# Early half-loads of two late expert-weight chunks into dead halves of the mixer arena, with the sum-of-squares scratch moved

A Trainium2 kernel in raw Bass, reviewed for correctness before it was run.

## The reference

~~~python
import math
import jax, jax.numpy as jnp
from jax import lax
import numpy as np
D_MODEL = 1024
BATCH = 1
SEQ = 256
DEPTH = 2
HEAD_DIM = 64
SWA_HEADS = 6
SWA_KV_HEADS = 2
SWA_WINDOW = 128
SWA_BLOCK = 128
SSD_HEADS = 6
SSD_HEAD_DIM = 64
SSD_D_INNER = SSD_HEADS * SSD_HEAD_DIM
SSD_GROUPS = 2
SSD_STATE = 64
SSD_CONV = 5
SSD_CHUNK = 128
DIFF_HEADS = 4
DIFF_QK_DIM = 32
DIFF_V_DIM = 2 * DIFF_QK_DIM
DIFF_Q_BLOCK = 128
N_ALIBI_HEADS = SWA_HEADS + DIFF_HEADS
A_Q_DIM = SWA_HEADS * HEAD_DIM
A_KV_DIM = SWA_KV_HEADS * HEAD_DIM
SSD_BC_DIM = SSD_GROUPS * SSD_STATE
SSD_CONV_DIM = SSD_D_INNER + 2 * SSD_BC_DIM
SSD_DT_DIM = 2 * SSD_HEADS
DIFF_QK_WIDTH = DIFF_HEADS * 2 * DIFF_QK_DIM
DIFF_V_WIDTH = DIFF_HEADS * DIFF_V_DIM
D_IN = A_Q_DIM + 2 * A_KV_DIM + SSD_D_INNER + SSD_CONV_DIM + SSD_DT_DIM + 2 * DIFF_QK_WIDTH + DIFF_V_WIDTH
D_MIX = A_Q_DIM + SSD_D_INNER + DIFF_V_WIDTH
N_EXPERT_GROUPS = 4
EXPERTS_PER_GROUP = 8
N_EXPERTS = N_EXPERT_GROUPS * EXPERTS_PER_GROUP
EXPERT_TOP_K = 2
D_FF_EXPERT = 512
NORM_EPS = 1e-6
kernel_name = 'hymba_style_hybrid_encoder_hmoe'
def rms_norm(x, w):
    xf = x.astype(jnp.float32)
    y = xf * lax.rsqrt(jnp.mean(xf * xf, axis=-1, keepdims=True) + NORM_EPS)
    return (y * w.astype(jnp.float32)).astype(x.dtype)
def alibi_slopes():
    return jnp.exp2(-8.0 * jnp.arange(1, N_ALIBI_HEADS + 1, dtype=jnp.float32) / N_ALIBI_HEADS)
def windowed_gqa_sink(q, k, v, sink, slopes):
    b, s = q.shape[0], q.shape[1]
    nb = s // SWA_BLOCK
    rep = SWA_HEADS // SWA_KV_HEADS
    f32 = jnp.float32
    qb = q.reshape(b, nb, SWA_BLOCK, SWA_KV_HEADS, rep, HEAD_DIM)
    pad = ((0, 0), (SWA_BLOCK, SWA_BLOCK), (0, 0), (0, 0))
    kp = jnp.pad(k, pad).reshape(b, nb + 2, SWA_BLOCK, SWA_KV_HEADS, HEAD_DIM)
    vp = jnp.pad(v, pad).reshape(b, nb + 2, SWA_BLOCK, SWA_KV_HEADS, HEAD_DIM)
    def band(t):
        return jnp.concatenate([t[:, :-2], t[:, 1:-1], t[:, 2:]], axis=2)
    kb, vb = band(kp), band(vp)
    scores = jnp.einsum('bnqgrd,bnkgd->bngrqk', qb, kb).astype(f32) * (HEAD_DIM ** -0.5)
    qi = jnp.arange(SWA_BLOCK)[:, None]
    kj = jnp.arange(3 * SWA_BLOCK)[None, :]
    rel = qi - kj + SWA_BLOCK
    kpos = jnp.arange(nb)[:, None] * SWA_BLOCK - SWA_BLOCK + jnp.arange(3 * SWA_BLOCK)[None, :]
    valid = (jnp.abs(rel) <= SWA_WINDOW)[None] & ((kpos >= 0) & (kpos < s))[:, None, :]
    bias = -slopes.astype(f32).reshape(SWA_KV_HEADS, rep)[:, :, None, None] * jnp.abs(rel).astype(f32)
    scores = jnp.where(valid[None, :, None, None], scores + bias[None, None], -jnp.inf)
    sink_l = sink.astype(f32).reshape(1, 1, SWA_KV_HEADS, rep, 1, 1)
    m = jnp.maximum(jnp.max(scores, axis=-1, keepdims=True), sink_l)
    p = jnp.exp(scores - m)
    denom = jnp.sum(p, axis=-1, keepdims=True) + jnp.exp(sink_l - m)
    probs = (p / denom).astype(v.dtype)
    out = jnp.einsum('bngrqk,bnkgd->bnqgrd', probs, vb)
    return out.reshape(b, s, SWA_HEADS * HEAD_DIM)
def diff_attention(q, k, v, lam_params, subln_w, slopes, lambda_init):
    b, s = q.shape[0], q.shape[1]
    nb = s // DIFF_Q_BLOCK
    f32 = jnp.float32
    lp = lam_params.astype(f32)
    lam = jnp.exp(jnp.sum(lp[0] * lp[1])) - jnp.exp(jnp.sum(lp[2] * lp[3])) + lambda_init
    qb = jnp.moveaxis(q.reshape(b, nb, DIFF_Q_BLOCK, DIFF_HEADS, 2, DIFF_QK_DIM), 1, 0)
    kpos = jnp.arange(s)
    sl = slopes.astype(f32)[None, :, None, None, None]
    def block(args):
        n, qn = args
        sc = jnp.einsum('bqhmd,bkhmd->bhmqk', qn, k).astype(f32) * (DIFF_QK_DIM ** -0.5)
        qpos = n * DIFF_Q_BLOCK + jnp.arange(DIFF_Q_BLOCK)
        dist = jnp.abs(qpos[:, None] - kpos[None, :]).astype(f32)
        a = jax.nn.softmax(sc - sl * dist, axis=-1)
        attn = (a[:, :, 0] - lam * a[:, :, 1]).astype(v.dtype)
        return jnp.einsum('bhqk,bkhd->bqhd', attn, v)
    out = lax.map(block, (jnp.arange(nb), qb))
    out = jnp.moveaxis(out, 0, 1).reshape(b, s, DIFF_HEADS, DIFF_V_DIM)
    out = rms_norm(out, subln_w) * (1.0 - lambda_init)
    return out.reshape(b, s, DIFF_HEADS * DIFF_V_DIM)
def ssd_chunked(x, dt, a, bm, cm):
    b, s, h, p = x.shape
    nc = s // SSD_CHUNK
    rep = h // SSD_GROUPS
    f32 = jnp.float32
    xdt = (x.astype(f32) * dt[..., None]).reshape(b, nc, SSD_CHUNK, h, p)
    da = jnp.cumsum((dt * a).reshape(b, nc, SSD_CHUNK, h), axis=2)
    bh = jnp.repeat(bm.astype(f32), rep, axis=2).reshape(b, nc, SSD_CHUNK, h, SSD_STATE)
    ch = jnp.repeat(cm.astype(f32), rep, axis=2).reshape(b, nc, SSD_CHUNK, h, SSD_STATE)
    lower = jnp.tril(jnp.ones((SSD_CHUNK, SSD_CHUNK), dtype=bool))[None, None, :, :, None]
    seg = da[:, :, :, None, :] - da[:, :, None, :, :]
    decay = jnp.exp(jnp.where(lower, seg, -jnp.inf))
    y_diag = jnp.einsum('bclsh,bcshp->bclhp', jnp.einsum('bclhn,bcshn->bclsh', ch, bh) * decay, xdt)
    to_end = jnp.exp(da[:, :, -1:, :] - da)
    states = jnp.einsum('bclhn,bclhp->bchpn', bh * to_end[..., None], xdt)
    chunk_decay = jnp.exp(da[:, :, -1, :])
    def step(carry, inp):
        st, dec = inp
        return carry * dec[:, :, None, None] + st, carry
    init = jnp.zeros((b, h, p, SSD_STATE), f32)
    _, prev = lax.scan(step, init, (jnp.moveaxis(states, 1, 0), jnp.moveaxis(chunk_decay, 1, 0)))
    prev = jnp.moveaxis(prev, 0, 1)
    y_off = jnp.einsum('bclhn,bchpn->bclhp', ch * jnp.exp(da)[..., None], prev)
    return (y_diag + y_off).reshape(b, s, h, p).astype(x.dtype)
def ssd_mixer(z, xbc, dt_raw, conv_w, conv_b, dt_bias, a_log, d_skip, norm_w):
    b, s = z.shape[0], z.shape[1]
    f32 = jnp.float32
    half = SSD_CONV // 2
    xbc = lax.conv_general_dilated(xbc, conv_w[:, None, :], window_strides=(1,), padding=[(half, half)],
                                   dimension_numbers=('NWC', 'WIO', 'NWC'), feature_group_count=SSD_CONV_DIM)
    xbc = jax.nn.silu(xbc + conv_b)
    xs, bm, cm = jnp.split(xbc, [SSD_D_INNER, SSD_D_INNER + SSD_BC_DIM], axis=-1)
    xs = xs.reshape(b, s, SSD_HEADS, SSD_HEAD_DIM)
    bm = bm.reshape(b, s, SSD_GROUPS, SSD_STATE)
    cm = cm.reshape(b, s, SSD_GROUPS, SSD_STATE)
    dt = jax.nn.softplus(dt_raw.astype(f32).reshape(b, s, 2, SSD_HEADS) + dt_bias.astype(f32))
    a = -jnp.exp(a_log.astype(f32))
    y_fwd = ssd_chunked(xs, dt[:, :, 0], a[0], bm, cm)
    def flip(t):
        return jnp.flip(t, axis=1)
    y_bwd = flip(ssd_chunked(flip(xs), flip(dt[:, :, 1]), a[1], flip(bm), flip(cm)))
    y = y_fwd + y_bwd + d_skip[:, None] * xs
    y = y.reshape(b, s, SSD_D_INNER) * jax.nn.silu(z)
    return rms_norm(y, norm_w)
def hierarchical_moe(h, w_rg, b_rg, w_re, b_re, w_gate, w_up, w_down):
    b, s, d = h.shape
    f32 = jnp.float32
    t = h.reshape(b * s, d)
    g_logits = (t @ w_rg + b_rg).astype(f32)
    g_sel = jnp.argmax(g_logits, axis=-1)
    g_gate = jnp.take_along_axis(jax.nn.softmax(g_logits, axis=-1), g_sel[:, None], axis=-1)
    e_logits = (t @ w_re + b_re).astype(f32).reshape(-1, N_EXPERT_GROUPS, EXPERTS_PER_GROUP)
    e_in = jnp.take_along_axis(e_logits, g_sel[:, None, None], axis=1)[:, 0]
    top_p, top_i = lax.top_k(jax.nn.softmax(e_in, axis=-1), EXPERT_TOP_K)
    combine = g_gate * top_p / jnp.sum(top_p, axis=-1, keepdims=True)
    expert_id = g_sel[:, None] * EXPERTS_PER_GROUP + top_i
    weights = jnp.sum(jax.nn.one_hot(expert_id, N_EXPERTS, dtype=f32) * combine[..., None], axis=1)
    weights = weights.astype(t.dtype)
    out = jnp.zeros_like(t)
    for gi in range(N_EXPERT_GROUPS):
        sl = slice(gi * EXPERTS_PER_GROUP, (gi + 1) * EXPERTS_PER_GROUP)
        hg = jnp.einsum('td,edf->tef', t, w_gate[sl])
        hu = jnp.einsum('td,edf->tef', t, w_up[sl])
        act = jax.nn.silu(hg) * hu * weights[:, sl, None]
        out = out + jnp.einsum('tef,efd->td', act, w_down[sl])
    return out.reshape(b, s, d)
def setup_inputs(seed: int = 0) -> dict:
    key = jax.random.key(seed)
    ks = jax.random.split(key, 24)
    f32 = jnp.float32
    def nrm(k, shape, scale):
        return jax.random.normal(k, shape, f32) * scale
    def gain(k, shape):
        return 1.0 + 0.02 * jax.random.normal(k, shape, f32)
    dt0 = jnp.exp(jax.random.uniform(ks[7], (DEPTH, 2, SSD_HEADS), f32, math.log(1e-3), math.log(1e-1)))
    return {
        'x': nrm(ks[0], (BATCH, SEQ, D_MODEL), 1.0),
        'attn_norm_w': gain(ks[1], (DEPTH, D_MODEL)),
        'w_in': nrm(ks[2], (DEPTH, D_MODEL, D_IN), D_MODEL ** -0.5),
        'swa_sink': nrm(ks[3], (DEPTH, SWA_HEADS), 0.5),
        'ssd_conv_w': nrm(ks[4], (DEPTH, SSD_CONV, SSD_CONV_DIM), SSD_CONV ** -0.5),
        'ssd_conv_b': nrm(ks[5], (DEPTH, SSD_CONV_DIM), 0.02),
        'ssd_dt_bias': dt0 + jnp.log(-jnp.expm1(-dt0)),
        'ssd_a_log': jnp.log(jax.random.uniform(ks[8], (DEPTH, 2, SSD_HEADS), f32, 1.0, 16.0)),
        'ssd_d': gain(ks[9], (DEPTH, SSD_HEADS)),
        'ssd_norm_w': gain(ks[10], (DEPTH, SSD_D_INNER)),
        'diff_lambda': nrm(ks[11], (DEPTH, 4, DIFF_QK_DIM), 0.1),
        'diff_subln_w': gain(ks[12], (DEPTH, DIFF_V_DIM)),
        'w_out': nrm(ks[13], (DEPTH, D_MIX, D_MODEL), D_MIX ** -0.5),
        'ffn_norm_w': gain(ks[14], (DEPTH, D_MODEL)),
        'w_router_group': nrm(ks[15], (DEPTH, D_MODEL, N_EXPERT_GROUPS), D_MODEL ** -0.5),
        'b_router_group': nrm(ks[16], (DEPTH, N_EXPERT_GROUPS), 0.01),
        'w_router_expert': nrm(ks[17], (DEPTH, D_MODEL, N_EXPERTS), D_MODEL ** -0.5),
        'b_router_expert': nrm(ks[18], (DEPTH, N_EXPERTS), 0.01),
        'w_gate': nrm(ks[19], (DEPTH, N_EXPERTS, D_MODEL, D_FF_EXPERT), D_MODEL ** -0.5),
        'w_up': nrm(ks[20], (DEPTH, N_EXPERTS, D_MODEL, D_FF_EXPERT), D_MODEL ** -0.5),
        'w_down': nrm(ks[21], (DEPTH, N_EXPERTS, D_FF_EXPERT, D_MODEL), D_FF_EXPERT ** -0.5),
        'final_norm_w': gain(ks[22], (D_MODEL,)),
    }
def reference(x, attn_norm_w, w_in, swa_sink, ssd_conv_w, ssd_conv_b, ssd_dt_bias, ssd_a_log, ssd_d,
              ssd_norm_w, diff_lambda, diff_subln_w, w_out, ffn_norm_w, w_router_group, b_router_group,
              w_router_expert, b_router_expert, w_gate, w_up, w_down, final_norm_w):
    b, s = x.shape[0], x.shape[1]
    slopes = alibi_slopes()
    swa_slopes, diff_slopes = slopes[:SWA_HEADS], slopes[SWA_HEADS:]
    sizes = [A_Q_DIM, A_KV_DIM, A_KV_DIM, SSD_D_INNER, SSD_CONV_DIM, SSD_DT_DIM,
             DIFF_QK_WIDTH, DIFF_QK_WIDTH, DIFF_V_WIDTH]
    offsets = [int(o) for o in np.cumsum(sizes)[:-1]]
    for l in range(DEPTH):
        h = rms_norm(x, attn_norm_w[l])
        proj = h @ w_in[l]
        a_q, a_k, a_v, b_z, b_xbc, b_dt, c_q, c_k, c_v = jnp.split(proj, offsets, axis=-1)
        y_a = windowed_gqa_sink(a_q.reshape(b, s, SWA_HEADS, HEAD_DIM),
                                a_k.reshape(b, s, SWA_KV_HEADS, HEAD_DIM),
                                a_v.reshape(b, s, SWA_KV_HEADS, HEAD_DIM), swa_sink[l], swa_slopes)
        y_b = ssd_mixer(b_z, b_xbc, b_dt, ssd_conv_w[l], ssd_conv_b[l], ssd_dt_bias[l], ssd_a_log[l],
                        ssd_d[l], ssd_norm_w[l])
        lambda_init = 0.8 - 0.6 * math.exp(-0.3 * l)
        y_c = diff_attention(c_q.reshape(b, s, DIFF_HEADS, 2, DIFF_QK_DIM),
                             c_k.reshape(b, s, DIFF_HEADS, 2, DIFF_QK_DIM),
                             c_v.reshape(b, s, DIFF_HEADS, DIFF_V_DIM),
                             diff_lambda[l], diff_subln_w[l], diff_slopes, lambda_init)
        x = x + jnp.concatenate([y_a, y_b, y_c], axis=-1) @ w_out[l]
        h = rms_norm(x, ffn_norm_w[l])
        x = x + hierarchical_moe(h, w_router_group[l], b_router_group[l], w_router_expert[l],
                                 b_router_expert[l], w_gate[l], w_up[l], w_down[l])
    return rms_norm(x, final_norm_w)
_drawn_inputs = setup_inputs
def setup_inputs(seed=0):
    import zlib
    import numpy as np
    out = dict(_drawn_inputs(seed))
    spreads = {}
    factors = {'swa_sink': 4.771,
     'diff_subln_w': 9.645,
     'b_router_group': 8.607,
     'b_router_expert': 9.336,
     'final_norm_w': 22.726,
     'ssd_d': 3.683,
     'ssd_norm_w': 2.834,
     'ffn_norm_w': 3.366}
    for name, (base, spread) in spreads.items():
        noise = np.random.default_rng([zlib.crc32(name.encode()), seed]).standard_normal(out[name].shape)
        drawn = base * np.exp(spread * noise) if base else spread * noise
        out[name] = __import__('jax').numpy.asarray(drawn.astype(out[name].dtype))
    for name, factor in factors.items():
        out[name] = (out[name] * factor).astype(out[name].dtype)
    return out
~~~

## The kernel before

This version passed the check below.

Parts that the change does not touch are left out, as marked.

~~~python
import math
from contextlib import ExitStack
import concourse.bass as bass
from concourse import mybir
ALU = mybir.AluOpType
ACT = mybir.ActivationFunctionType
AX_X = mybir.AxisListType.X
F32 = mybir.dt.float32
BF16 = mybir.dt.bfloat16
I32 = mybir.dt.int32
P = 128
DEPTH, SEQ, D = 2, 256, 1024
TT = SEQ // P
KC = D // P
EPS = 1e-6
NEG = -1e30
A_H, A_KV, A_D = 6, 2, 64
REP = A_H // A_KV
WINDOW = 128
S_H, S_P, S_N, S_G, TAPS = 6, 64, 64, 2, 5
S_IN = S_H * S_P
S_REP = S_H // S_G
C_H, C_QK, C_V = 4, 32, 64
A_Q, A_K = A_H * A_D, A_KV * A_D
S_CONV = S_IN + 2 * S_G * S_N
CC = S_CONV // P
O_AQ = 0
O_AK = O_AQ + A_Q
O_AV = O_AK + A_K
O_Z = O_AV + A_K
O_XBC = O_Z + S_IN
O_DT = O_XBC + S_CONV
O_CQ = O_DT + 2 * S_H
O_CK = O_CQ + 2 * C_H * C_QK
O_CV = O_CK + 2 * C_H * C_QK
D_IN = O_CV + C_H * C_V
D_MIX = A_Q + S_IN + C_H * C_V
MC = D_MIX // P
SLOPE = [2.0 ** (-8.0 * (i + 1) / (A_H + C_H)) for i in range(A_H + C_H)]
A_SCALE, C_SCALE = A_D ** -0.5, C_QK ** -0.5
W_IN_PIECES = [[(O_XBC, 512)], [(O_XBC + 512, O_CQ - O_XBC - 512), (O_CV, D_IN - O_CV)], [(O_AQ, O_AV)], [(O_AV, O_XBC - O_AV)],
               [(O_CQ, O_CV - O_CQ)]]
IN_WIDTH = [sum(w for _, w in piece) for piece in W_IN_PIECES]
DC = 2 * S_H + C_H * C_V
W_OUT_PIECES = [(0, 512), (512, 512)]
OUT_ROWS = MC // 2
PIECES = len(W_IN_PIECES) + len(W_OUT_PIECES)
PW = 512
NG, EPG = 4, 8
NE = NG * EPG
FF = 512
FC = FF // P
SLOTS = 32
NQ = P // SLOTS
GQ, DQ = FF // NQ, D // NQ
MORE = SEQ // SLOTS - 1
HALF = KC // 2
SUM_ORDER = (0, 2, 3, 1)
CHUNK = KC * PW
RING, LATE, REACH = 8, 3, 7
EDGES = (0, NE - 1)
WEIGHTS = ([("in", n) for n in range(len(W_IN_PIECES))] + [("out", n) for n in range(len(W_OUT_PIECES))]
           + [(part, e) for e in range(NE) for part in (("front", "back", "down") if e in EDGES else ("gate", "up", "down"))])
PLACE = {c: n for n, c in enumerate(WEIGHTS)}
SPLIT = PLACE["front", 0] + RING + LATE
SPARE_E = WEIGHTS[SPLIT][1]
assert WEIGHTS[SPLIT][0] == "down"
ALL = [(li, part, n) for li in range(DEPTH) for part, n in WEIGHTS]
K_AN, K_FN, K_CW, K_CB = 0, KC, 2 * KC, 2 * KC + CC * TAPS
NCOL = K_CB + CC
ROWS = 3 * 32 + 2 * S_H
R_SN = 0
R_SL = R_SN + S_IN
ROW0 = R_SL + C_V
R_D = 0
R_DTB = R_D + S_H
R_AL = R_DTB + 2 * S_H
R_SK = R_AL + 2 * S_H
R_LP = R_SK + A_H
R_LI = R_LP + 4 * C_QK
R_RB = R_LI + 2
NROW = R_RB + NG + NE
NROUTER = KC + 3
ORDER = """
# ... lines 85 to 94 left out
STEPS = [(name, *map(int, index)) for name, *index in (step.split(".") for step in ORDER.split())]
ON_PE = {"xT", "rs", "xbc", "dc", "cq", "aq", "ak", "cum", "xs", "cB", "cumT", "rows", "aS", "cS", "y", "v", "z", "pT", "ck", "oa", "od",
         "sS", "yn", "oS", "cn", "outA", "outC", "outB", "fT", "lk", "seed", "cnt", "rank", "ov", "busy"}
ON_DVE = {"ya", "xc2", "wt", "cnt", "sq", "xbc", "cq", "aq", "ak", "ck", "par", "lam", "dt", "dta", "conv", "silu", "cum", "cb", "row", "sc", "nm",
          "z", "zs", "y", "sS", "yn", "oS", "cn", "sd", "rs2", "lg", "rank", "ov"}
ON_ACT = {"sq", "rs", "par", "lam", "dta", "cumT", "silu", "seg", "sc", "v", "zs", "yq", "pT", "dc", "oa", "od",
          "xT", "xs", "cb", "sa", "xn2", "route"}
FT_ON_ACT = (3,)
def shared(step):
    return step[0] == "fT"
def on(engine, step):
    if engine == "pe":
        return step[0] in ON_PE
    if shared(step):
        return (step[1] in FT_ON_ACT) == (engine == "act")
    if engine == "dve" and step == ("oS", 0):
        return False
    return step[0] in (ON_DVE if engine == "dve" else ON_ACT)
COUNT = {e: {} for e in ("pe", "act", "dve")}
for _e in COUNT:
    for _s in STEPS:
        if on(_e, _s):
            COUNT[_e][_s] = len(COUNT[_e]) + 1
def piece_of(step):
    kind = step[0]
    if kind in ("outA", "outC", "outB"):
        return len(W_IN_PIECES) + (kind == "outB")
    return {"xbc": int(step[-1] == 4), "dc": 1, "aq": 2, "ak": 2, "v": 3, "z": 3, "cq": 4, "ck": 4}.get(kind)
USERS = [[step for step in COUNT["pe"] if piece_of(step) == n] for n in range(PIECES)]
FREED_BY = [steps[-1] for steps in USERS]
HT_USERS = [step for step in COUNT["pe"] if piece_of(step) in range(len(W_IN_PIECES))]
LATE_FREED_BY = [("y", S_H // 2 - 1), ("outB", NQ - 1), ("lk", NQ - 1)]
def freed_when(li, part, n):
    if part in ("in", "out"):
        return (li, 0, PE_PLACE[FREED_BY[n if part == "in" else len(W_IN_PIECES) + n]])
    return (li, 1 + n, {"front": 0, "down": 2}.get(part, 1))
def place_chunks():
    slot_of, held_by = {}, {}
    free = [((-1, 0, 0), s, None) for s in range(RING)]
    for li, part, n in ALL:
        if (part, n) == WEIGHTS[0]:
            free = [f for f in free if f[1] < RING]
            free += [((li, 0, PE_PLACE[step]), RING + i, ("late", i)) for i, step in enumerate(LATE_FREED_BY)]
        at_home = part in ("in", "out") or (part, n) == ("front", 0)
        usable = [f for f in free if f[1] < RING] if at_home else free
        if part == "up":
            usable = [f for f in usable if abs(f[1] - slot_of[li, "gate", n]) <= REACH]
        pick = min(usable, key=lambda f: f[0])
        free.remove(pick)
        slot_of[li, part, n], held_by[li, part, n] = pick[1], pick[2]
        when = freed_when(li, part, n)
        free.append((when, pick[1], (li, part, n)))
    return slot_of, held_by
PE_PLACE = {step: i for i, step in enumerate(COUNT["pe"])}
SLOT_OF, HELD_BY = place_chunks()
TRANSFERS = {c: len(W_IN_PIECES[c[2]]) if c[1] == "in" else 2 if c[1] in ("front", "back") else 1 for c in ALL}
USES = {c: TRANSFERS[c] + sum(TRANSFERS[b] for b in ALL[:i] if SLOT_OF[b] == SLOT_OF[c]) for i, c in enumerate(ALL)}
def reader(step):
    if shared(step):
        return "act" if step[1] in FT_ON_ACT else "dve"
    return "dve" if step[0] in ("xbc", "cq", "aq", "ak", "ck", "cum", "cb", "z", "sc", "y", "sS", "yn", "oS", "cn", "lg", "cnt", "rank", "ov") else "act"
PE_STEPS = list(COUNT["pe"])
BUSY = (5, 2)
FIRST_OUT = min(PE_STEPS.index(("outA", 0)), PE_STEPS.index(("outC", 0)))
AT = {step: i for i, step in enumerate(STEPS)}
HEAD = [i % A_KV * REP + i // A_KV for i in range(A_H)]
def tenants(step):
    if step[0] == "aS":
        return [("sc", A_KV * step[1] + i) for i in range(A_KV)]
    if step[0] == "cS":
        return [("sc", A_H + 4 * step[1] + i) for i in range(4)]
    if step[0] == "cB":
        return [("cb", g) for g in range(S_G)]
    if step[0] == "rows":
        return [("seg", 2 * step[1] + a, d) for a in range(2) for d in range(2)]
    if step[0] == "oS":
        return [("oS", 1)] * (1 - step[1])
    if step[0] == "busy":
        return []
    if step[0] == "lk":
        return [("lg",)] * (step[1] == 0)
    return [step]
def read_at(tenant):
    at = AT[tenant]
    if tenant[0] == "pT" and tenant[1] >= 2:
        h = tenant[1]
        at = max(at, AT["oa", min(h // 2 - 1, 2)] if h < A_H + 2 else AT["od", 0])
    return at
BANK, HELD = {}, {}
_held_by = {}
for _i, _s in enumerate(PE_STEPS):
    if _s[0] == "seed":
        continue
    for _t in tenants(_s):
# ... lines 189 to 192 left out
        else:
            _b = min(range(0 if _i < FIRST_OUT and _s[0] != "oS" else 4, 8), key=lambda k: (read_at(_held_by[k]) if k in _held_by else -1, k))
        BANK[_t] = _b
        if _b in _held_by and _s[0] not in ("outC", "outB"):
            HELD.setdefault(_s, []).append(_held_by[_b])
        _held_by[_b] = _t
def build_encoder(nc, x_in, cols, rows, w_in, w_out, w_router, w_gate, w_up, w_down, final_w, out):
    with ExitStack() as ctx:
        def sem(name):
            return ctx.enter_context(nc.semaphore(name))
        base = [-(-nc.sbuf_base // 64) * 64]
        def sb(name, shape, dt=F32, at=None):
            size = math.prod(shape[1:]) * (2 if dt == BF16 else 4)
            here = at[0] if at is not None else base[0]
# ... lines 207 to 234 left out
        E = [[sb(f"E{i}{d}", [P, 3, P], at=q) for d in range(2)] for i in range(2)]
# ... lines 236 to 241 left out
        mixT = hT
        aqT = sb("aqT", [P, REP, SEQ], at=q)
        akT = sb("akT", [P, SEQ], at=q)
        cqT = sb("cqT", [P, 2, SEQ], at=q)
# ... lines 246 to 248 left out
        PAD = SEQ + TAPS - 1
# ... lines 250 to 270 left out
        sp = sb("sp", [P, 4, TT * 2 * S_H], at=m)
        cum = sb("cum", [P, TT, 3, 2 * S_H], at=m)
        den = sb("den", [P, 14, TT], at=m)
        low = sb("low", [P, 14, TT], at=m)
        sunk = sb("sunk", [P, A_H, TT], at=m)
        aneg = sb("aneg", [P, 2 * S_H], at=m)
        taps = sb("taps", [P, CC * (TAPS + 1)], at=m)
        nsink = sb("nsink", [P, A_H], at=m)
        lam = sb("lam", [P, 4], at=m)
        lpt = sb("lpt", [P, 2, C_QK], at=m)
        wr = sb("wr", [P, KC, NG + NE], at=m)
        upto = sb("upto", [P, P], at=m)
        since = sb("since", [P, P], at=m)
        before = sb("before", [P, P], at=m)
        ones = sb("ones", [P, P], at=m)
        dist = sb("dist", [P, TT * P + P], at=m)
        distw = sb("distw", [P, TT * P + P], at=m)
        q = [arena]
        squares = sb("squares", [P, TT, D], at=q)
        hT2 = sb("hT2", [P, KC, SEQ], at=q)
        assert q[0] <= base[0]
        m2 = [base[0]]
        xh = sb("xh", [P, TT, D], at=m2)
        st2 = sb("st2", [P, 8], at=m2)
        part = sb("part", [P, TT, NQ], at=m2)
        fnw = sb("fnw", [P, KC], at=m2)
        choice = m2[0]
        lgt = sb("lgt", [P, TT, NG + NE], at=m2)
        ga = sb("ga", [P, 4, TT, NG], at=m2)
        gs = sb("gs", [P, 12, TT], at=m2)
        em = sb("em", [P, 2, TT, NE], at=m2)
        ta = sb("ta", [P, TT, NE], at=m2)
        oh = sb("oh", [P, 2, TT, NE], at=m2)
        sel = sb("sel", [P, TT, NE], at=m2)
        q = [choice]
        Pw = [sb(f"Pw{i}", [P, TT, P], at=q) for i in range(2)]
        m2[0] = max(m2[0], q[0])
        R = sb("R", [P, TT, NE], at=m2)
        W = sb("W", [P, TT, NE], at=m2)
        cnt = sb("cnt", [NE, 2 + MORE], at=m2)
        Pb = [sb(f"Pb{i}", [P, TT, SLOTS], at=m2) for i in range(2)]
        m2[0] = -(-m2[0] // 512) * 512
        spare = sb("spare", [P, CHUNK // 2], at=m2)
        PwT = [sb(f"PwT{i}", [P, TT, P], at=scratch) for i in range(2)]
        PwTx = sb("PwTx", [P, TT, P], at=scratch)
        xg = [sb(f"xg{i}", [P, KC, SLOTS], at=scratch) for i in range(2)]
        ysb = sb("ysb", [P, DQ], at=scratch)
        ysbx = sb("ysbx", [P, DQ], at=scratch)
        th = sb("th", [P, GQ], at=scratch)
        actT = sb("actT", [P, P], at=scratch)
        assert scratch[0] <= x_end
        m3 = [late[0]]
        fw = sb("fw", [P, D], at=m3)
        fin = sb("fin", [P, TT, D], at=m3)
        assert max(m[0], m2[0], m3[0]) <= nc.sbuf_usable_end, (m[0], m2[0], m3[0], nc.sbuf_usable_end)
        ps = [ctx.enter_context(nc.psum_tensor(f"ps{i}", [P, 512], F32)) for i in range(8)]
# ... lines 327 to 334 left out
        M = {n: sem(n) for n in names}
        V = {n: sem("extra_" + n) for n in names}
# ... lines 337 to 339 left out
        NCONST = [3 + 14 * (li + 1) for li in range(DEPTH)]
        def nth(li, who, *steps):
            return li * len(COUNT[who]) + max(COUNT[who][step] for step in steps)
        def chunk(li, part, n):
            slot = SLOT_OF[li, part, n]
            return slot, landed[slot], 16 * USES[li, part, n]
        def gate_half(li, e):
            return 0 if e in EDGES else int(chunk(li, "gate", e)[0] > chunk(li, "up", e)[0]) * GQ
        def passes_before(eng, e):
            return eng.value_load(more[0:1, NE + e:NE + e + 1], min_val=0, max_val=DEPTH * 2 * SEQ // SLOTS)
# ... lines 350 to 354 left out
        def _(sp_):
            x_v = x_in.rearrange("o (t p) d -> p (o t) d", p=P)
            sp_.dma_start(x[:, :, :], x_v).then_inc(x_loaded, 16)
            def load(li, part, n):
                slot, signal, _ = chunk(li, part, n)
                to = ring[:, slot, :]
                if part == "in":
                    to = to[:, 0:KC * IN_WIDTH[n]].rearrange("p (k n) -> p k n", k=KC)
                    for c0, w in W_IN_PIECES[n][1:]:
                        sp_.dma_start(to[:, :, IN_WIDTH[n] - w:], w_in[li, :, c0:c0 + w].rearrange("(k p) n -> p k n", p=P)
                                      ).then_inc(signal, 16)
                    c0, w = W_IN_PIECES[n][0]
                    to, src = to[:, :, 0:w], w_in[li, :, c0:c0 + w].rearrange("(k p) n -> p k n", p=P)
                    if n == 0:
                        sp_.dma_start(to[:, 0:HALF, :], src[:, 0:HALF, :]).then_inc(head_landed, 16)
                        to, src = to[:, HALF:, :], src[:, HALF:, :]
                elif part == "out":
                    to = to.rearrange("p (c n) -> p c n", c=OUT_ROWS)
                    src = w_out[li, n * OUT_ROWS * P:(n + 1) * OUT_ROWS * P, :].rearrange("(c p) n -> p c n", p=P)
                elif part == "down":
                    src = w_down[li, n, :, :].rearrange("(p c) d -> p (c d)", c=FC)
                    if n == SPARE_E:
                        to, src = to[:, FC // 2 * D:], src[:, FC // 2 * D:]
                    elif n == NE - 1:
                        half = FC // 2 * D
                        sp_.dma_start(to[:, 0:half], src[:, 0:half]).then_inc(last_down_half, 16)
                        to, src = to[:, half:], src[:, half:]
                elif part in ("gate", "up"):
                    src = (w_gate if part == "gate" else w_up)[li, n, :, :].rearrange("(p k) f -> p (k f)", k=KC)
                else:
                    k0 = HALF * FF * (part == "back")
                    for h, w in enumerate((w_gate, w_up)):
                        src = w[li, n, :, :].rearrange("(p k) f -> p (k f)", k=KC)[:, k0:k0 + HALF * FF]
                        sp_.dma_start(to[:, h * HALF * FF:(h + 1) * HALF * FF], src).then_inc(signal, 16)
                    return
                sp_.dma_start(to, src).then_inc(signal, 16)
            def wait_freed(li, holder):
                if holder[0] == "late":
                    step = LATE_FREED_BY[holder[1]]
                    sp_.wait_ge(done["pe"], nth(li, "pe", step))
                    if step[0] == "y":
                        sp_.wait_ge(done["dve"], nth(li, "dve", step))
                    elif step[0] == "lk":
                        sp_.wait_ge(done["dve"], nth(li, "dve", ("rs2",)))
                    return
                li, part, n = holder
                if part in ("in", "out"):
                    step = FREED_BY[n if part == "in" else len(W_IN_PIECES) + n]
                    sp_.wait_ge(done["pe"], nth(li, "pe", step))
                elif part == "front":
                    sp_.wait_ge(M["front_mm"], len(EDGES) * li + EDGES.index(n) + 1)
                else:
                    sp_.wait_ge(M["down_mm" if part == "down" else "hidden_mm"], li * NE + n + 1)
            def load_params(li):
                sp_.dma_start(colp[:, :], cols[li, :, :]).then_inc(params_ready, 16)
                sp_.dma_start(rowp[:, :], rows[li, ROW0:ROW0 + NROW].partition_broadcast(P)).then_inc(params_ready, 16)
            def load_wr(li):
                sp_.dma_start(wr[:, :, :], w_router[li, :, :].rearrange("(k p) n -> p k n", p=P)).then_inc(wr_ready, 16)
            def load_router(li):
                for b in range(KC):
                    sp_.dma_start(fnk[b::KC, :], cols[li, :, K_FN + b:K_FN + b + 1].rearrange("(k a) o -> a (k o)", k=KC),
                                  allow_slow_non_contiguous=True
                                  ).then_inc(router_ready, 16)
                sp_.dma_start(snw[:, :], rows[li, R_SN:R_SN + S_IN].rearrange("(c p) -> p c", p=P), allow_slow_non_contiguous=True
                              ).then_inc(router_ready, 16)
                for half in range(2):
                    sp_.dma_start(slw[half * C_V:(half + 1) * C_V, :], rows[li, R_SL:R_SL + C_V].rearrange("(p o) -> p o", o=1),
                                  allow_slow_non_contiguous=True).then_inc(router_ready, 16)
            for li in range(DEPTH):
                for i, (part, n) in enumerate(WEIGHTS):
                    if i == SPLIT:
                        sp_.wait_ge(done["pe"], nth(li, "pe", ("ov",)))
                        sp_.dma_start(spare[:, :], w_down[li, SPARE_E, :, :].rearrange("(p c) d -> p (c d)", c=FC)[:, 0:FC // 2 * D]
                                      ).then_inc(spare_landed, 16)
                    if HELD_BY[li, part, n] is not None:
                        wait_freed(li, HELD_BY[li, part, n])
                    if li == 0 and i == 0:
                        load_params(0)
                    load(li, part, n)
                    if li == 0 and i == RING - 1:
                        load_router(0)
                        load_wr(0)
                    if li > 0 and i == PIECES - 1:
                        sp_.wait_ge(M["down_mm"], (li - 1) * NE + SPARE_E + 1)
                        load_wr(li)
                    if li + 1 < DEPTH and i == PLACE["front", 0] + RING + LATE - 1:
                        sp_.wait_ge(done["dve"], nth(li, "dve", ("lg",)))
                        sp_.wait_ge(done["act"], nth(li, "act", ("xn2",)))
                        load_params(li + 1)
                        load_router(li + 1)
            sp_.wait_ge(bank_summed, DEPTH * NQ)
            sp_.dma_start(fw[:, :], final_w.partition_broadcast(P)).then_inc(fw_loaded, 16)
            out_v = out.rearrange("o (t p) d -> p (o t) d", p=P)
            for t in range(TT):
                sp_.wait_ge(final_dve, t + 2)
                sp_.dma_start(out_v[:, t, :], fin[:, t, :]).then_inc(stored, 16)
            sp_.wait_ge(stored, 16 * TT)
        @block.gpsimd
        def _(pool):
# ... lines 454 to 470 left out
            for li in range(DEPTH):
                if li > 0:
                    pool.wait_ge(M["down_mm"], (li - 1) * NE + SPARE_E + 1)
                for t in (upto, since, before, ones):
                    put(g.memset(t[:, :], 1.0))
                put(g.iota(dist[:, :], pattern=[[-1, TT * P + P]], base=P, channel_multiplier=1,
                           allow_small_or_imprecise_dtypes=True))
                sync()
                row = [[1, P]]
                back = [[-1, P]]
                put(g.affine_select(out=upto[:, :], in_=upto[:, :], compare_op=ALU.is_ge, fill=0.0, base=0,
                                    pattern=row, channel_multiplier=-1))
# ... lines 483 to 503 left out
        def _(pe):
# ... lines 505 to 516 left out
            def hidden(S, tokens, li, e):
                if e in EDGES:
                    for half, part in enumerate(("front", "back")):
                        slot, signal, count = chunk(li, part, e)
                        both = ring[:, slot, :].rearrange("p (h n) -> p h n", h=2)
                        pe.wait_ge(signal, count)
                        for k in range(HALF):
                            for j in range(NQ):
                                o = k * FF + j * GQ
                                last = mm(b_gate[j * SLOTS:(j + 1) * SLOTS, 0:2 * GQ], tokens[:, half * HALF + k, :],
                                          both[:, :, o:o + GQ], start=(half + k == 0), stop=(half == 1 and k == HALF - 1))
                        last.then_inc(S["hidden_mm" if half else "front_mm"], 1)
                    return
                (a, a_signal, a_count), (b, b_signal, b_count) = chunk(li, "gate", e), chunk(li, "up", e)
# ... lines 531 to 538 left out
                last.then_inc(S["hidden_mm"], 1)
            def down(S, li, e):
                slot, signal, count = chunk(li, "down", e)
                if e == NE - 1:
# ... lines 543 to 545 left out
                else:
                    pe.wait_ge(signal, count)
                for c in range(FC):
                    if e == SPARE_E and e < NE - 1 and c == FC // 2:
                        pe.wait_ge(signal, count)
                    w = spare if e == SPARE_E and c < FC // 2 else ring[:, slot, :]
                    if e == NE - 1 and c == FC // 2:
                        pe.wait_ge(signal, count)
                    for j in range(NQ):
                        o = c * D + j * DQ
# ... lines 556 to 565 left out
            for li in range(DEPTH):
                def piece(n, step=None):
                    part = ("in", n) if n < len(W_IN_PIECES) else ("out", n - len(W_IN_PIECES))
                    slot, signal, count = chunk(li, *part)
                    if n == 0 and step == HT_USERS[0]:
                        pe.wait_ge(head_landed, 16 * (li + 1))
                    elif step is None or step == USERS[n][0]:
                        pe.wait_ge(signal, count)
                    if part[0] == "out":
                        return ring[:, slot, :].rearrange("p (c n) -> p c n", c=OUT_ROWS)
# ... lines 576 to 580 left out
                for s in steps:
# ... lines 582 to 692 left out
                    elif kind == "oS":
                        c = s[1]
                        pe.wait_ge(done["act"], nth(li, "act", ("od", c)))
                        sums = ps[BANK["oS", 1]]
                        for t in range(TT):
                            o = c * TT * 2 + t * 2
                            last = mm(sums[:, o:o + 2], zT[:, c, t * P:(t + 1) * P], heads[:, :], start=True, stop=True)
                    elif kind == "cn":
                        n = 2 * TT * 2
                        pe.wait_ge(done["dve"], nth(li, "dve", ("oS", 1)))
                        for c in range(2):
                            for t in range(TT):
# ... lines 705 to 747 left out
                    elif kind in ("outA", "outC", "outB"):
# ... lines 749 to 755 left out
                        elif s == ("outB", 0):
                            pe.wait_ge(done["dve"], nth(li, "dve", ("cn",)))
                        for t in range(TT):
                            for c in range(*{"outA": (0, REP), "outC": (REP, 2 * REP), "outB": (2 * REP, MC)}[kind]):
# ... lines 760 to 798 left out
                    if li > 0 and s == HT_USERS[0]:
                        continue
                    last.then_inc(done["pe"], 2 if li > 0 and s == ("rs",) else 1)
                first = li * NE
                pe.wait_ge(done["act"], nth(li, "act", ("xn2",)))
# ... lines 804 to 841 left out
            for li in range(DEPTH):
                for e in range(NE):
# ... lines 844 to 847 left out
                    with pe.Fori(0, more_e) as j:
# ... lines 849 to 858 left out
                        pe.wait_ge(V["actT_ready"], i)
                        down(V, li, e)
                        pe.wait_ge(V["places_copied"], i)
                        pe.wait_ge(V["y_copied"], i)
# ... lines 863 to 866 left out
        def _(act):
            A = nc.scalar.activation
            act.wait_ge(ident_ready, 2)
            A(tmp[:, 0:1], ident[:, 0:1], ACT.Square)
            act.wait_ge(x_loaded, 16)
            def act_tanh(S, li, e, n):
# ... lines 873 to 875 left out
            def y_copy(S, y, n):
                act.wait_ge(S["down_mm"], n)
                A(y[:, :], b_y[:, 0:DQ], ACT.Copy).then_inc(S["y_copied"], 1)
            def places_copy(S, to, n):
                act.wait_ge(S["places_mm"], n)
                A(to[:, :, :].rearrange("p t c -> p (t c)"), b_places[:, 0:SEQ], ACT.Copy).then_inc(S["places_copied"], 1)
            for li in range(DEPTH):
                if li > 0:
                    act.wait_ge(sums_read_dve, 2 * li)
                for s in STEPS:
                    if not on("act", s):
                        continue
                    kind = s[0]
                    bank = ps[BANK[s]] if s in BANK else None
                    act.drain()
                    if kind in ON_PE:
                        act.wait_ge(done["pe"], nth(li, "pe", s))
                    if kind == "sq":
                        last = A(xn[:, 1, :], x[:, 1, :], ACT.Square, accum_out=root[:, 1:2])
                    elif kind == "sa":
                        j = s[1]
                        cs = slice(j * DQ, (j + 1) * DQ)
                        act.wait_ge(done["dve"], nth(li, "dve", ("xc2", j)))
                        for t in range(TT):
                            last = A(squares[:, t, cs], xh[:, t, cs], ACT.Square, accum_out=part[:, t, j:j + 1])
                    elif kind == "rs":
                        last = A(root_row[:, :], bank[:, 0:SEQ], ACT.Copy)
                    elif kind == "xT":
                        if s[1] == 0:
                            act.wait_ge(params_ready, (li + 1) * 16 * 2)
                        for a in range(2):
                            k = 2 * s[1] + a
                            last = A(hT[:, k, :], bank[:, a * SEQ:(a + 1) * SEQ], ACT.Copy, scale=colp[:, K_AN + k:K_AN + k + 1])
                    elif kind == "xn2":
                        act.wait_ge(done["dve"], nth(li, "dve", ("rs2",)))
                        A(fnw[:, :], colp[:, K_FN:K_FN + KC], ACT.Copy)
                        act.wait_ge(done["pe"], nth(li, "pe", ("fT", KC // 2 - 1)))
                        for t in range(TT):
                            last = A(xh[:, t, :], xh[:, t, :], ACT.Copy, scale=st2[:, TT + t:TT + t + 1])
                    elif kind == "par":
                        act.wait_ge(params_ready, (li + 1) * 16 * 2)
                        last = A(aneg[:, :], rowp[:, R_AL:R_AL + 2 * S_H], ACT.Exp)
                    elif kind == "lam":
# ... lines 919 to 943 left out
                    elif kind == "yq":
                        act.wait_ge(done["dve"], nth(li, "dve", ("y", s[1])))
                        last = A(zT[:, s[1], :], yT[:, s[1], :], ACT.Square)
                    elif kind == "cumT":
                        last = A(cumT[0:ROWS, :, :].rearrange("p d t -> p (d t)"), bank[0:ROWS, :], ACT.Copy)
# ... lines 949 to 969 left out
                    elif kind == "pT":
                        h = s[1]
                        if h >= 2:
# ... lines 973 to 976 left out
                            else:
                                act.wait_ge(done["pe"], nth(li, "pe", ("od", 0)))
                        last = A(ptb[h % 2][:, :, :].rearrange("p a b -> p (a b)"), bank[:, :], ACT.Copy)
                    elif kind == "oa":
# ... lines 981 to 1018 left out
                for j in (2, 3):
                    act.wait_ge(bank_summed, NQ * li + SUM_ORDER.index(j) + 1)
                    A(x[:, :, j * DQ:(j + 1) * DQ], ps[j][:, :].rearrange("p (t c) -> p t c", t=TT), ACT.Copy).then_inc(sums_read_act, 1)
            act.drain()
            A(xh[:, 0, D // 2:], x[:, 0, D // 2:], ACT.Square, accum_out=part[:, 0, 1:2])
            A(xh[:, 1, D // 2:], x[:, 1, D // 2:], ACT.Square, accum_out=part[:, 1, 1:2]).then_inc(final_act, 1)
        @block.vector
        def _(dve):
# ... lines 1027 to 1075 left out
            def activate(S, li, e, n):
# ... lines 1077 to 1081 left out
                dve.drain()
                v.transpose(actT[:, :].rearrange("p (c s) -> p c s", c=FC), th[:, :].rearrange("p (q c) -> p c q", c=FC)
                            ).then_inc(S["actT_ready"], 1)
            def tokens_ready(S, to, n):
                dve.wait_ge(S["gather_mm"], n)
                v.transpose(to[:, :, :], b_prep[:, 0:DQ].rearrange("p (q k) -> p k q", k=KC))
                dve.drain()
                v.tensor_tensor(to[:, :, :], to[:, :, :], fnw[:, :].unsqueeze(2).broadcast_to([P, KC, SLOTS]), ALU.mult
                                ).then_inc(S["xg_ready"], 1)
            for li in range(DEPTH):
                if li > 0:
                    dve.wait_ge(sums_read_act, 2 * li)
                for s in STEPS:
                    if not on("dve", s):
                        continue
                    kind = s[0]
                    bank = ps[BANK[s]] if s in BANK else None
                    dve.drain()
                    if kind == "oS":
                        v.tensor_scalar(slwc[:, :], slw[:, :], rowp[:, R_LI + 1:R_LI + 2], None, ALU.mult)
                        first = den[:, A_H::2, :].rearrange("p (c a) t -> p c t a", c=2)
                        v.tensor_tensor(sq0[:, :].rearrange("p (c t a) -> p c t a", c=2, t=TT), first, first, ALU.mult)
                        dve.drain()
                    if kind in ON_PE:
                        dve.wait_ge(done["pe"], nth(li, "pe", s))
                    if kind == "sq":
                        v.scalar_tensor_tensor(xn[:, 0, :], x[:, 0, :], 1.0, x[:, 0, :], ALU.mult, ALU.mult,
                                               accum_out=root[:, 0:1])
                        dve.wait_ge(done["act"], nth(li, "act", ("sq",)))
                        last = rsqrt(root, TT, 1.0 / D)
                    elif kind == "sd":
                        cs = slice((NQ - 1) * DQ, D)
                        for t in range(TT):
                            last = v.scalar_tensor_tensor(squares[:, t, cs], xh[:, t, cs], 1.0, xh[:, t, cs], ALU.mult, ALU.mult,
                                                          accum_out=part[:, t, NQ - 1:NQ])
                    elif kind == "rs2":
                        dve.wait_ge(done["act"], nth(li, "act", ("sa", NQ - 2)))
                        v.tensor_reduce(st2[:, 0:TT], part[:, :, :], AX_X, ALU.add)
                        last = rsqrt(st2, TT, 1.0 / D)
                    elif kind == "xc2":
                        j = s[1]
                        cs = slice(j * DQ, (j + 1) * DQ)
                        dve.wait_ge(done["pe"], nth(li, "pe", ("outB", j)))
                        last = v.tensor_tensor(xh[:, :, cs], ps[j][:, :].rearrange("p (t c) -> p t c", t=TT), x[:, :, cs], ALU.add)
                    elif kind == "par":
                        dve.wait_ge(consts_ready, NCONST[li])
                        dve.wait_ge(done["act"], nth(li, "act", ("par",)))
                        v.tensor_scalar(taps[:, :], colp[:, K_CW:NCOL], 0.5, None, ALU.mult)
                        v.tensor_scalar(nsink[:, :], rowp[:, R_SK:R_SK + A_H], -1.0, None, ALU.mult)
                        v.memset(dta[:, :, :], 0.0)
                        v.memset(xpad[:, :, 0:TAPS // 2], 0.0)
                        v.memset(xpad[:, :, TAPS // 2 + SEQ:], 0.0)
                        for a in range(2):
                            r = slice(a * S_P, (a + 1) * S_P)
                            v.tensor_copy(dcol[r, :], rowp[r, R_D + a:R_D + S_H:2])
                        lp = rowp[:, R_LP:R_LP + 4 * C_QK].rearrange("p (a b d) -> p a b d", a=2, b=2)
                        v.tensor_tensor(lpt[:, :, :], lp[:, :, 0, :], lp[:, :, 1, :], ALU.mult)
                        dve.drain()
                        v.tensor_scalar(aneg[:, :], aneg[:, :], -1.0, None, ALU.mult)
                        dve.drain()
                        last = v.tensor_reduce(lam[:, 0:2], lpt[:, :, :], AX_X, ALU.add)
                    elif kind in ("xbc", "cq", "aq", "ak", "ck"):
# ... lines 1144 to 1146 left out
                        if kind in ("aq", "cq"):
                            q0 = s[1] + (REP if kind == "cq" else 0)
                            last = v.scalar_tensor_tensor(to, bank[:, 0:SEQ], qscale[:, q0:q0 + 1], root_row[:, :], ALU.mult, ALU.mult)
                        else:
# ... lines 1151 to 1235 left out
                    elif kind == "sc":
                        u = s[1]
                        dve.wait_ge(done["pe"], nth(li, "pe", ("aS", u // A_KV) if u < A_H else ("cS", (u - A_H) // 4)))
                        if u >= 3:
                            w = u - 3
# ... lines 1241 to 1302 left out
                    elif kind == "lg":
                        n = NG + NE
                        dve.wait_ge(done["pe"], nth(li, "pe", ("lk", NQ - 1)))
                        for t in range(TT):
                            v.scalar_tensor_tensor(lgt[:, t, :], bank[:, t * n:(t + 1) * n], st2[:, 2 + t:3 + t],
# ... lines 1308 to 1412 left out
def kernel(**inputs):
# ... lines 1414 to 1434 left out
    for name, v in given.items():
        v = np.ascontiguousarray(v)
        arrays[f"in_{name}"] = v
        args.append(nc.dram_tensor(f"in_{name}", v.shape, mybir.dt.from_np(v.dtype), kind="ExternalInput").ap())
    args.append(nc.dram_tensor("out", (1, SEQ, D), F32, kind="ExternalOutput").ap())
# ... lines 1440 to 1442 left out
~~~

## The change

Two of the three late ring slots lie over mixer buffers whose halves die at different times. The change splits the weight chunk for each of these slots into two DMAs. The dead half is fetched as soon as its mixer tenants are finished, and the other half after the old release point. To free the first half of the last slot, the throwaway output of the FFN-norm square sums moves from `squares` to the spent distance tables `dist` and `distw`, which also removes the wait on `rs2`.

~~~diff
--- before.py
+++ after.py
@@ -144,11 +144,15 @@
         slot_of[li, part, n], held_by[li, part, n] = pick[1], pick[2]
         when = freed_when(li, part, n)
         free.append((when, pick[1], (li, part, n)))
     return slot_of, held_by
+EARLY_HALF = {1: 1, 2: 0}
 PE_PLACE = {step: i for i, step in enumerate(COUNT["pe"])}
 SLOT_OF, HELD_BY = place_chunks()
-TRANSFERS = {c: len(W_IN_PIECES[c[2]]) if c[1] == "in" else 2 if c[1] in ("front", "back") else 1 for c in ALL}
+HALVED = {c: h[1] for c, h in HELD_BY.items() if h is not None and h[0] == "late" and h[1] in EARLY_HALF}
+LATE_CHUNK = {late: c[1:] for c, late in HALVED.items()}
+EARLY_AT = {1: PLACE[LATE_CHUNK[1]] - 1, 2: PLACE[LATE_CHUNK[1]]}
+TRANSFERS = {c: 2 if c in HALVED else len(W_IN_PIECES[c[2]]) if c[1] == "in" else 2 if c[1] in ("front", "back") else 1 for c in ALL}
 USES = {c: TRANSFERS[c] + sum(TRANSFERS[b] for b in ALL[:i] if SLOT_OF[b] == SLOT_OF[c]) for i, c in enumerate(ALL)}
 def reader(step):
     if shared(step):
         return "act" if step[1] in FT_ON_ACT else "dve"
@@ -285,9 +289,9 @@
         ones = sb("ones", [P, P], at=m)
         dist = sb("dist", [P, TT * P + P], at=m)
         distw = sb("distw", [P, TT * P + P], at=m)
         q = [arena]
-        squares = sb("squares", [P, TT, D], at=q)
+        q[0] += CHUNK // 2 * 4
         hT2 = sb("hT2", [P, KC, SEQ], at=q)
         assert q[0] <= base[0]
         m2 = [base[0]]
         xh = sb("xh", [P, TT, D], at=m2)
@@ -387,16 +391,25 @@
                         src = w[li, n, :, :].rearrange("(p k) f -> p (k f)", k=KC)[:, k0:k0 + HALF * FF]
                         sp_.dma_start(to[:, h * HALF * FF:(h + 1) * HALF * FF], src).then_inc(signal, 16)
                     return
                 sp_.dma_start(to, src).then_inc(signal, 16)
+            def load_half(li, part, n, half):
+                slot, signal, _ = chunk(li, part, n)
+                w = {"gate": w_gate, "up": w_up, "down": w_down}[part][li, n, :, :].rearrange("(p k) f -> p (k f)", k=KC if part != "down" else FC)
+                r = slice(half * CHUNK // 2, (half + 1) * CHUNK // 2)
+                sp_.dma_start(ring[:, slot, r], w[:, r]).then_inc(signal, 16)
+            def wait_dead(li, late):
+                if late == 1:
+                    sp_.wait_ge(done["pe"], nth(li, "pe", ("aS", REP - 1), ("cS", 1)))
+                else:
+                    sp_.wait_ge(done["dve"], nth(li, "dve", ("cn",)))
+                    sp_.wait_ge(done["pe"], nth(li, "pe", ("od", 1), ("oS", 1)))
             def wait_freed(li, holder):
                 if holder[0] == "late":
                     step = LATE_FREED_BY[holder[1]]
                     sp_.wait_ge(done["pe"], nth(li, "pe", step))
                     if step[0] == "y":
                         sp_.wait_ge(done["dve"], nth(li, "dve", step))
-                    elif step[0] == "lk":
-                        sp_.wait_ge(done["dve"], nth(li, "dve", ("rs2",)))
                     return
                 li, part, n = holder
                 if part in ("in", "out"):
                     step = FREED_BY[n if part == "in" else len(W_IN_PIECES) + n]
@@ -425,13 +438,20 @@
                     if i == SPLIT:
                         sp_.wait_ge(done["pe"], nth(li, "pe", ("ov",)))
                         sp_.dma_start(spare[:, :], w_down[li, SPARE_E, :, :].rearrange("(p c) d -> p (c d)", c=FC)[:, 0:FC // 2 * D]
                                       ).then_inc(spare_landed, 16)
+                    for late, before_i in EARLY_AT.items():
+                        if i == before_i:
+                            wait_dead(li, late)
+                            load_half(li, *LATE_CHUNK[late], EARLY_HALF[late])
                     if HELD_BY[li, part, n] is not None:
                         wait_freed(li, HELD_BY[li, part, n])
                     if li == 0 and i == 0:
                         load_params(0)
-                    load(li, part, n)
+                    if (li, part, n) in HALVED:
+                        load_half(li, part, n, 1 - EARLY_HALF[HALVED[li, part, n]])
+                    else:
+                        load(li, part, n)
                     if li == 0 and i == RING - 1:
                         load_router(0)
                         load_wr(0)
                     if li > 0 and i == PIECES - 1:
@@ -896,9 +916,9 @@
                         j = s[1]
                         cs = slice(j * DQ, (j + 1) * DQ)
                         act.wait_ge(done["dve"], nth(li, "dve", ("xc2", j)))
                         for t in range(TT):
-                            last = A(squares[:, t, cs], xh[:, t, cs], ACT.Square, accum_out=part[:, t, j:j + 1])
+                            last = A(distw[:, 0:DQ], xh[:, t, cs], ACT.Square, accum_out=part[:, t, j:j + 1])
                     elif kind == "rs":
                         last = A(root_row[:, :], bank[:, 0:SEQ], ACT.Copy)
                     elif kind == "xT":
                         if s[1] == 0:
@@ -1111,9 +1131,9 @@
                         last = rsqrt(root, TT, 1.0 / D)
                     elif kind == "sd":
                         cs = slice((NQ - 1) * DQ, D)
                         for t in range(TT):
-                            last = v.scalar_tensor_tensor(squares[:, t, cs], xh[:, t, cs], 1.0, xh[:, t, cs], ALU.mult, ALU.mult,
+                            last = v.scalar_tensor_tensor(dist[:, 0:DQ], xh[:, t, cs], 1.0, xh[:, t, cs], ALU.mult, ALU.mult,
                                                           accum_out=part[:, t, NQ - 1:NQ])
                     elif kind == "rs2":
                         dve.wait_ge(done["act"], nth(li, "act", ("sa", NQ - 2)))
                         v.tensor_reduce(st2[:, 0:TT], part[:, :, :], AX_X, ALU.add)
~~~

## The check

The check is the build for the chip, then a run in the instruction-level simulator with its race detector on. The run must end, and the outputs must be finite and agree with the reference within bounds. The ways it can end:

A. it passes
B. a data race: two accesses to the same memory (SBUF, PSUM or DRAM) that nothing orders, a PSUM bank conflict among them
C. a semaphore race: a wait that different increments can meet, or an increment or clear that is not ordered with a wait and can change what the wait sees
D. deadlock or hang: instructions wait on each other for ever, whether the build finds the cycle, the simulator stops, or the run times out
E. NaN or inf turns up in an output or on the way
F. wrong values: finite, but they differ from the reference by more than the check allows
G. a read of memory that was never written or still holds another tile's data, or an access out of bounds
H. the build refuses the kernel: no space, an operand or instruction that the hardware rules do not allow, or a check of the builder such as low-precision accumulation
I. the chip stops the program with an error

## The review, before the run

**Which chunks are halved.** `LATE_CHUNK` drops the layer, so both layers must place the same chunks. Before `outB.3`, five `in` slots, late 0 and the `out0` slot come free, filling places 8 to 14. Late 1 and the `out1` slot tie, and `min` takes the late entry because it is earlier in `free`. So late 1 is place 15 (`down 2`), `out1`'s slot goes to `gate 3`, and late 2 is place 17 (`up 3`).

For `up 3`, `REACH` needs |10 − slot of `gate 3`| ≤ 7. Layer 0 gives 10 − 6 = 4. In layer 1, `out1` inherits the `in` slot freed last in layer 0. Slot 3 or 4 gives 7 or 6, but slot 2 (`aq`/`ak` last) would break the mapping. `ORDER` is hidden; pieces load with v/z and cq/ck last, so 3 or 4 is likely.

**Semaphore counts.** `TRANSFERS` is 2 for halved chunks. `load_half` runs twice per layer on `landed[slot]`, once at `EARLY_AT` (places 14 and 15) and once in place of `load`. PE waits for the full `16 * USES`, so the landing order of the halves is irrelevant. The previous layer's transfers on that slot were already waited for. Safe.

**Shapes.** `CHUNK // 2` is 2048 elements. Down is [128, 4·1024] and up is [128, 8·512], the same flattening as `load`. `EARLY_HALF` and `1 - EARLY_HALF` cover both halves once.

**Deadlock.** SP waits at places 14 and 15 for mixer steps. Those steps need only `in`/`out` pieces and parameters issued by place 7. `cn` precedes `outB`, which SP waits for next anyway. Safe.

**Late 1, half 1.** `aqT` 768 + `akT` 256 + `cqT` 512, plus a `ckT` of 512, is exactly 2048. Their readers are the score matmuls, and `wait_dead` waits for `("aS", REP - 1), ("cS", 1)`, the last of each. The `mixT` half still waits for `outB.3`.

**Late 2, half 0.** `q[0] += CHUNK // 2 * 4` skips 8192 bytes, the old size of `squares`, so `hT2` does not move and its half still waits for `lk.3`. Earlier tenants are guarded by DVE `cn` and PE `od.1`, `oS.1`. PE order covers `oa` and `pT`, and `oS.1` itself waits for ACT `od.1`. A tenant read by a hidden `busy` step or by a later DVE step would escape, but nothing shown does so.

**`dist`/`distw` as scratch.** Each is 384 wide and `DQ` is 256, so the writes fit. ACT writes `distw` after `xc2.j`, which follows every DVE `sc`; DVE writes `dist` in its own order. Pool rewrites `dist` in layer 1 after only `down_mm` of `SPARE_E`, while `xh`, `R`, `W` and `Pb` are still live. The tables therefore cannot overlap those, nor `part` or `st2`. The spare DMA waits for PE `ov`, which follows `lg` and `rs2`; `rs2` waits for `("sa", NQ - 2)`. Pool's rewrite is ordered behind the same chain. Safe.

**`rs2` wait removed.** It protected only `squares` from the late 2 load. No norm scratch remains in that slot.

**Least trusted place.** In `sa` and `sd`, the two `t` trips now write the same 256 columns with no drain between them, where `squares[:, t, cs]` was disjoint. This is a same-engine write after write of data nobody reads. ScalarE and VectorE queues are strict FIFO (Trainium skill, PSUM page). The kernel already relies on in-order completion: only the `t = 1` instruction signals, yet `rs2` reads `part` from both trips. The real results, in `part[:, t, j]`, stay disjoint. A strict detector could still report the overlap.

**Numerics.** The accumulated sums are unchanged.

Chances: A 0.62, B 0.25, C 0.02, D 0.03, E 0.01, F 0.03, G 0.02, H 0.02, I 0.00.

Forecast: A

## The result

The version failed with a data race.

~~~text
RaceCondition: Single-core race (core 0)
WRITE(distw_115) without proper synchronization with prior op WRITE(distw_115) which is Activation instruction #139, but this WRITE is only synchronized with Activation instructions through #138.
Prior Instruction I-14665 : ACT Activation wait:S[dve_step_done]>=83 out=[dt.float32@distw_115_set:[[384, 128], [1, 256]], dt.float32@part_119_set:[[8, 128], [1, 1]]] in=[dt.float32@xh_117_set:[[2048, 128], [1, 256]], 0, 1, 0] func=ActivationFunctionType.Square 
Current Instruction I-14666 : ACT Activation out=[dt.float32@distw_115_set:[[384, 128], [1, 256]], dt.float32@part_119_set+4:[[8, 128], [1, 1]]] in=[dt.float32@xh_117_set+1024:[[2048, 128], [1, 256]], 0, 1, 0] func=ActivationFunctionType.Square  update:S[act_step_done]++1
~~~

## The repair

A later version passed the same check. Against the failing version:

~~~diff
--- before.py
+++ after.py
@@ -277,22 +277,23 @@
         den = sb("den", [P, 14, TT], at=m)
         low = sb("low", [P, 14, TT], at=m)
         sunk = sb("sunk", [P, A_H, TT], at=m)
         aneg = sb("aneg", [P, 2 * S_H], at=m)
         taps = sb("taps", [P, CC * (TAPS + 1)], at=m)
         nsink = sb("nsink", [P, A_H], at=m)
         lam = sb("lam", [P, 4], at=m)
         lpt = sb("lpt", [P, 2, C_QK], at=m)
         wr = sb("wr", [P, KC, NG + NE], at=m)
+        before = sb("before", [P, P], at=m)
+        ones = sb("ones", [P, P], at=m)
+        unread = sb("unread", [P, 2 * TT, DQ], at=[m[0]])
         upto = sb("upto", [P, P], at=m)
         since = sb("since", [P, P], at=m)
-        before = sb("before", [P, P], at=m)
-        ones = sb("ones", [P, P], at=m)
         dist = sb("dist", [P, TT * P + P], at=m)
         distw = sb("distw", [P, TT * P + P], at=m)
         q = [arena]
         q[0] += CHUNK // 2 * 4
         hT2 = sb("hT2", [P, KC, SEQ], at=q)
         assert q[0] <= base[0]
         m2 = [base[0]]
         xh = sb("xh", [P, TT, D], at=m2)
         st2 = sb("st2", [P, 8], at=m2)
@@ -911,19 +912,19 @@
                     if kind in ON_PE:
                         act.wait_ge(done["pe"], nth(li, "pe", s))
                     if kind == "sq":
                         last = A(xn[:, 1, :], x[:, 1, :], ACT.Square, accum_out=root[:, 1:2])
                     elif kind == "sa":
                         j = s[1]
                         cs = slice(j * DQ, (j + 1) * DQ)
                         act.wait_ge(done["dve"], nth(li, "dve", ("xc2", j)))
                         for t in range(TT):
-                            last = A(distw[:, 0:DQ], xh[:, t, cs], ACT.Square, accum_out=part[:, t, j:j + 1])
+                            last = A(unread[:, t, :], xh[:, t, cs], ACT.Square, accum_out=part[:, t, j:j + 1])
                     elif kind == "rs":
                         last = A(root_row[:, :], bank[:, 0:SEQ], ACT.Copy)
                     elif kind == "xT":
                         if s[1] == 0:
                             act.wait_ge(params_ready, (li + 1) * 16 * 2)
                         for a in range(2):
                             k = 2 * s[1] + a
                             last = A(hT[:, k, :], bank[:, a * SEQ:(a + 1) * SEQ], ACT.Copy, scale=colp[:, K_AN + k:K_AN + k + 1])
                     elif kind == "xn2":
@@ -1126,19 +1127,19 @@
                         dve.wait_ge(done["pe"], nth(li, "pe", s))
                     if kind == "sq":
                         v.scalar_tensor_tensor(xn[:, 0, :], x[:, 0, :], 1.0, x[:, 0, :], ALU.mult, ALU.mult,
                                                accum_out=root[:, 0:1])
                         dve.wait_ge(done["act"], nth(li, "act", ("sq",)))
                         last = rsqrt(root, TT, 1.0 / D)
                     elif kind == "sd":
                         cs = slice((NQ - 1) * DQ, D)
                         for t in range(TT):
-                            last = v.scalar_tensor_tensor(dist[:, 0:DQ], xh[:, t, cs], 1.0, xh[:, t, cs], ALU.mult, ALU.mult,
+                            last = v.scalar_tensor_tensor(unread[:, 2 + t, :], xh[:, t, cs], 1.0, xh[:, t, cs], ALU.mult, ALU.mult,
                                                           accum_out=part[:, t, NQ - 1:NQ])
                     elif kind == "rs2":
                         dve.wait_ge(done["act"], nth(li, "act", ("sa", NQ - 2)))
                         v.tensor_reduce(st2[:, 0:TT], part[:, :, :], AX_X, ALU.add)
                         last = rsqrt(st2, TT, 1.0 / D)
                     elif kind == "xc2":
                         j = s[1]
                         cs = slice(j * DQ, (j + 1) * DQ)
                         dve.wait_ge(done["pe"], nth(li, "pe", ("outB", j)))
~~~

## Which parts matter

Each of these was run through the same check:

- only the part of the repair at lines 286 to 289 (from `upto = sb("upto", [P, P], at=m)`) of the failing version: failed with a data race, as before
- the repair without its part at lines 920 to 920 (from `last = A(distw[:, 0:DQ], xh[:, t, cs], ACT.Square, accum_out=part[:, t`) of the failing version: failed with a data race, as before
- the repair without its part at lines 1135 to 1135 (from `last = v.scalar_tensor_tensor(dist[:, 0:DQ], xh[:, t, cs], 1.0, xh[:, `) of the failing version: failed with a data race ("RaceCondition: Single-core race (core 0) / WRITE(dist_115) without proper synchronization with prior op WRITE(unread_112) which is Activation instruction #144, but this WRITE is only synchronized with Activation instructions through #138. / Prior Instruction I-14675 : ACT Activation out=[dt.float32@unread_112_set+256:[[1024, 128], [1, 256]], dt.float32@part_120_set+6:[[8, 128], [1, 1]]] in=[dt.float32@xh_118_set+1536:[[2048, 128], [1, 256]], 0, 1, 0] func=ActivationFunctionType.Square  update:S[act_step_done]++1")

## Why

The fault is in step `sa`, where the change replaced a per-trip output with a shared one:

`last = A(distw[:, 0:DQ], xh[:, t, cs], ACT.Square, accum_out=part[:, t, j:j + 1])`

Both trips of `for t in range(TT)` write the same 256 columns of `distw`. In the passing version, `squares[:, t, cs]` gave each trip its own bytes, so nothing had to order the two instructions.

The operands identify the pair. `part` is [P, 2, 4], so its element offset is 4t + j; `xh` is [P, 2, 1024], so its offset is 1024t + 256j. The prior instruction has offsets 0 and 0: j = 0, t = 0. The current one has +4 and +1024: j = 0, t = 1. The two are adjacent, I-14665 and I-14666.

In `sa`, `act.drain()` stands once, at the head of the step. That fits the message: the second write is synchronised "through #138", while the first trip is #139. Between the trips there is no drain and no wait. The semaphore update is carried only by the second trip and comes after both. The detector does not accept issue order on ACT as an order between these overlapping writes.

The repair adds `unread`, [P, 4, 256], placed at `[m[0]]` without advancing `m`. It covers 4 · 256 · 4 = 4096 bytes. `upto` and `since` take 512 bytes each, and `dist` and `distw` 1536 each, which is also 4096. Moving `before` and `ones` ahead of `upto` makes these four contiguous and keeps the other two outside. The new scratch therefore costs no space.

`sa` now writes `unread[:, t, :]` and `sd` writes `unread[:, 2 + t, :]`. `sa` writes the same slice again only in a later step, after that step's `act.drain()`. This is a cure: within a step, no two of these writes share a byte.

The runs of parts decide the rest:

- The layout part alone failed as before, because `sa` still writes `distw[:, 0:DQ]` twice.
- The repair without the `sa` line failed as before, for the same reason.
- The repair without the `sd` line failed with a different race. With the new layout, `dist[:, 0:DQ]` is bytes 1024 to 2047 of the block, which is exactly `unread[:, 1, :]`. The prior write has `part` offset +6 and `xh` offset +1536, so j = 2, t = 1 on ACT. `sd` on DVE shows no wait for it.

So the `sd` line is necessary in this repair. That run does not show whether the two `sd` writes to `dist` in the failing version would have raced with each other. They have the same shape, but the failing run stopped earlier, at `sa`.

The half loads, the semaphore counts, the skipped `squares` space and the removed `rs2` wait have nothing to do with the fault. They are unchanged in the version that passes. A drain between the two trips, in both `sa` and `sd`, would be another candidate repair; not run.

## On a chip

Harm on a chip looks unlikely. In the code shown nobody reads the squares and the useful sums go to disjoint elements of `part`, so whichever write lands last makes no difference; ScalarE's queue is also strict FIFO (Trainium skill, PSUM page). This rests on the code and that page; nothing was run on a chip, and some readers of `distw` may be among the lines left out.

## The review in hindsight

The review found the exact place: "the two `t` trips now write the same 256 columns with no drain between them". It gave B 0.25 and still forecast A.

The step that went wrong was the excuse that followed: "The kernel already relies on in-order completion: only the `t = 1` instruction signals, yet `rs2` reads `part` from both trips." That is a different relation. An increment on a later instruction can stand for the completion of earlier ones. It does not make a second instruction wait before writing bytes that the first may still be writing. It also gave weight to the data being unread, while granting that "A strict detector could still report the overlap"; the check's definition of a race asks whether the two accesses are ordered, not whether the data is read.

The kernel showed its own convention. `tokens_ready` puts `dve.drain()` between two instructions that write `to` on one engine, the second of which also reads it. Every ACT and DVE step begins with a drain. Undrained pairs in the lines shown, such as the final `A(xh[:, 0, D // 2:], ...)` and `A(xh[:, 1, D // 2:], ...)`, write disjoint bytes, as the old `squares[:, t, cs]` did.

The repaired version passed with the half loads untouched, which supports the review's findings there.

## What to carry to other kernels

When an output that nobody reads is moved to a smaller scratch, check whether instructions that used to write separate slices now share bytes. Here the race detector reported two overlapping ScalarE writes with no drain or wait between them, although no code shown uses the data. A semaphore increment on the last of a group, even where it may stand for the whole group, does not order its members against each other. When the scratch is laid over existing tensors, move every engine's use of those bytes together, since a write left at an old name can collide with the new one.
